# A change to a kernel

A Trainium2 kernel in Tile for eight cores. Each change is traced through the code before it is run; then its result is given, and at the end why.

## The inputs

From the reference program:

~~~python
D_MODEL = 1024
BATCH = 1
SEQ = 1024
DEPTH = 1
GRID_W = 64
CTX_LEN = 256
D_SSD = D_MODEL
SSD_HEADDIM = 64
SSD_HEADS = D_SSD // SSD_HEADDIM
SSD_GROUPS = 4
SSD_HEADS_PER_GROUP = SSD_HEADS // SSD_GROUPS
SSD_STATE = 128
CONV_W = 5
CHUNK = 128
CONV_DIM = D_SSD + 2 * SSD_GROUPS * SSD_STATE
D_FOURIER = D_MODEL // 2
FOURIER_GROUPS = 4
FOURIER_CH = D_FOURIER // FOURIER_GROUPS
D_MIX = D_SSD + D_FOURIER
D_PROJ = D_SSD + CONV_DIM + 2 * SSD_HEADS + D_FOURIER
N_EXPERT_GROUPS = 4
EXPERTS_PER_GROUP = 8
N_EXPERTS = N_EXPERT_GROUPS * EXPERTS_PER_GROUP
TOP_K_INNER = 2
D_EXPERT = D_MODEL // 2
EXPERT_BLOCK = 128
EPS = 1e-6
kernel_name = 'hybrid_ssd_fourier_hmoe_dit_block'
_drawn_inputs = setup_float32
def setup_float32(seed: int = 0) -> dict:
    key = jax.random.key(0)
    ks = jax.random.split(key, 26)
    f32 = jnp.float32
    def nrm(k, shape, scale):
        return jax.random.normal(k, shape, f32) * scale
    def gain(k, shape):
        return 1.0 + 0.05 * jax.random.normal(k, shape, f32)
    dt0 = jnp.exp(jax.random.uniform(ks[10], (DEPTH, 2, SSD_HEADS), f32,
                                     math.log(1e-3), math.log(1e-1)))
    dt_bias = dt0 + jnp.log(-jnp.expm1(-dt0))
    a_log = jnp.log(jax.random.uniform(ks[11], (DEPTH, 2, SSD_HEADS), f32, 1.0, 16.0))
    return {
        'x': nrm(ks[0], (BATCH, SEQ, D_MODEL), 1.0),
        'c': nrm(ks[1], (BATCH, D_MODEL), 1.0),
        'ctx': nrm(ks[2], (BATCH, CTX_LEN, D_MODEL), 1.0),
        'c_ctx': nrm(ks[3], (D_MODEL,), 1.0),
        'w_mod': nrm(ks[4], (DEPTH, D_MODEL, 6 * D_MODEL), D_MODEL ** -0.5),
        'b_mod': nrm(ks[5], (DEPTH, 6 * D_MODEL), 0.02),
        'norm1': gain(ks[6], (DEPTH, D_MODEL)),
        'w_in': nrm(ks[7], (DEPTH, D_MODEL, D_PROJ), D_MODEL ** -0.5),
        'conv_w': nrm(ks[8], (DEPTH, CONV_W, CONV_DIM), CONV_W ** -0.5),
        'conv_b': nrm(ks[9], (DEPTH, CONV_DIM), 0.02),
        'dt_bias': dt_bias,
        'a_log': a_log,
        'd_skip': gain(ks[12], (DEPTH, SSD_HEADS)),
        'ssd_norm': gain(ks[13], (DEPTH, D_SSD)),
        'w_four': nrm(ks[14], (DEPTH, FOURIER_GROUPS, FOURIER_CH, FOURIER_CH), FOURIER_CH ** -0.5),
        'w_out': nrm(ks[15], (DEPTH, D_MIX, D_MODEL), D_MIX ** -0.5),
        'norm2': gain(ks[16], (DEPTH, D_MODEL)),
        'w_rg': nrm(ks[17], (DEPTH, D_MODEL, N_EXPERT_GROUPS), D_MODEL ** -0.5),
        'b_rg': nrm(ks[18], (DEPTH, N_EXPERT_GROUPS), 0.01),
        'w_re': nrm(ks[19], (DEPTH, N_EXPERT_GROUPS, D_MODEL, EXPERTS_PER_GROUP), D_MODEL ** -0.5),
        'b_re': nrm(ks[20], (DEPTH, N_EXPERT_GROUPS, EXPERTS_PER_GROUP), 0.01),
        'w_eg': nrm(ks[21], (DEPTH, N_EXPERTS, D_MODEL, D_EXPERT), D_MODEL ** -0.5),
        'w_eu': nrm(ks[22], (DEPTH, N_EXPERTS, D_MODEL, D_EXPERT), D_MODEL ** -0.5),
        'w_ed': nrm(ks[23], (DEPTH, N_EXPERTS, D_EXPERT, D_MODEL), D_EXPERT ** -0.5),
        'final_norm': gain(ks[24], (D_MODEL,)),
    }
def setup_float32(seed=0):
    import zlib
    import numpy as np
    out = dict(_drawn_inputs(seed))
    spreads = {}
    factors = {'d_skip': 5.047, 'b_rg': 3.161, 'b_re': 3.959}
    for name, (base, spread) in spreads.items():
        noise = np.random.default_rng([zlib.crc32(name.encode()), seed]).standard_normal(out[name].shape)
        drawn = base * np.exp(spread * noise) if base else spread * noise
        out[name] = jnp.asarray(drawn.astype(out[name].dtype))
    for name, factor in factors.items():
        out[name] = (out[name] * factor).astype(out[name].dtype)
    return out
def setup_inputs():
    return {k: jnp.asarray(v).astype(jnp.bfloat16) for k, v in setup_float32(0).items()}
~~~

## The kernel

This version passes the check below. Parts that the changes do not touch are left out, as marked.

~~~python
import numpy as np
import ml_dtypes
import concourse.bass as bass
from concourse import mybir
BF = mybir.dt.bfloat16
F32 = mybir.dt.float32
I32 = mybir.dt.int32
AF = mybir.ActivationFunctionType
OP = mybir.AluOpType
GROUPS = [list(range(8))]
EPS = 1e-6
def input_shard_spec():
    return {}
def _dbg(tc, name, ap):
    pass
def _consts(nc):
# ... lines 17 to 32 left out
    small = nc.inline_tensor(mat, name="kconst")
# ... lines 34 to 36 left out
    dft = np.stack([np.cos(a2), np.sin(a2)], axis=1)
    dft = dft.reshape(8, 128, 2, 512).transpose(1, 0, 2, 3).reshape(128, 8 * 2 * 512).astype(bf)
# ... lines 39 to 43 left out
    vals = nc.inline_tensor(v.reshape(128, 128).astype(bf), name="kvals")
    idf = nc.inline_tensor(np.eye(128).astype(np.float32), name="kidf")
    return small, dftt, vals, idf
_ORDER = ["ident", "mle", "mge", "mgt", "mlt", "ones", "iota", "cosc", "sinc", "alt"]
def kernel(tc, ins, outs):
    nc = tc.nc
    pid = nc.partition_id()
    g2 = pid // 2
    small_d, dft_d, vals_d, idf_d = _consts(nc)
    out = outs[0]
    V, S, T, G, SY = nc.vector, nc.scalar, nc.tensor, nc.gpsimd, nc.sync
    x_d = ins["x"][0, :, :]
    ctx_d = ins["ctx"][0, :, :]
    wmod_d = ins["w_mod"][0, :, :].rearrange("(p k) c -> p k c", k=8)
# ... lines 58 to 69 stand in the diff
            n = 512 if dtype == F32 else 1024
        return ps.tile([128, n], dtype, tag="bank", name=name)
    X = mybir.AxisListType.X
    cst = pp.tile([128, 128 * len(_ORDER)], BF, name="cst")
    C = {k: cst[:, 128 * n:128 * (n + 1)] for n, k in enumerate(_ORDER)}
    rows = pp.tile([128, 8, 512], F32, name="rows")
    yT_all = pp.tile([128, 8, 128], BF, name="yT_all")
    fT_all = pp.tile([128, 9, 128], BF, name="fT_all")
    xm = pp.tile([128, 1024], BF, name="xm")
    wr = pp.tile([128, 8, 36], BF, name="wr")
    wr32 = pp.tile([128, 8, 36], F32, name="wr32")
    brow = pp.tile([128, 36], BF, name="brow")
# ... lines 82 to 115 stand in the diff
        SY.dma_start(out=wc[:, :, 128 * j:128 * (j + 1)], in_=win_d[:, :, bass.ds(wcol[j], 128)])
    xr = []
    for t in range(10):
        a = pe1.tile([128, 1024], BF, name="xr%d" % t)
# ... lines 120 to 167 stand in the diff
    G.dma_start(out=fnrow[:], in_=ins["final_norm"][:].unsqueeze(0).partition_broadcast(128).rearrange("p o d -> p (o d)"))
    G.dma_start(out=wr[:, :, 0:4], in_=ins["w_rg"][0, :, :].rearrange("(p k) e -> p k e", k=8))
    for g in range(4):
        G.dma_start(out=wr[:, :, 4 + 8 * g:12 + 8 * g], in_=ins["w_re"][0, g, :, :].rearrange("(p k) e -> p k e", k=8))
    G.dma_start(out=brow[:, 0:4], in_=ins["b_rg"][0:1, :].partition_broadcast(128).rearrange("p o d -> p (o d)"))
# ... lines 173 to 201 stand in the diff
        for i in range(n):
            t = n0 + i
            sq = sqs[t % 2]
            if t % 2 == 0:
                S.activation(sq[:], xr[t][:], AF.Square, accum_out=ss[:, i:i + 1])
            else:
                V.scalar_tensor_tensor(sq[:], xr[t][:], 1.0, xr[t][:], OP.mult, OP.mult, accum_out=ss[:, i:i + 1])
        V.tensor_scalar(ss[:, 0:n], ss[:, 0:n], 1.0 / 1024, EPS, OP.mult, OP.add)
# ... lines 210 to 216 stand in the diff
            for i in range(n):
                T.transpose(b[:, 128 * i:128 * (i + 1)], xr[n0 + i][:, 128 * k:128 * (k + 1)], C["ident"])
            dst = hT[:, k, 128 * n0:128 * (n0 + n)]
            if ev % 2 == 0:
                S.activation(dst, b[:, 0:128 * n], AF.Identity, scale=s1[:, v, k:k + 1], bias=b1[:, v, k:k + 1])
            else:
                V.tensor_scalar(dst, b[:, 0:128 * n], s1[:, v, k:k + 1], b1[:, v, k:k + 1], OP.mult, OP.add)
            ev += 1
    ab = p1.tile([128, 128], BF, name="ab")
# ... lines 226 to 232 left out
    b = bank(BF)
    for k in range(8):
        T.transpose(b[:, 128 * k:128 * (k + 1)], wf[:, k, :], C["ident"])
    V.tensor_copy(wfT[:], b[:].rearrange("p (k q) -> p k q", k=8))
    for hf in range(2):
        b = bank()
        for k in range(4):
            T.matmul(b[:, 128 * k:128 * (k + 1)], lhsT=wfT[:, 4 * hf + k, :], rhs=ab[:], start=True, stop=True)
        V.tensor_copy(wt[:, 4 * hf:4 * hf + 4, 0:128], b[:].rearrange("p (k q) -> p k q", k=4))
# ... lines 242 to 273 stand in the diff
        for k in range(8):
            T.matmul(b[:, 0:n], lhsT=wc[:, k, 128 * j:128 * (j + 1)], rhs=hT[:, k, o:o + n], start=(k == 0), stop=(k == 7))
        return b
    def proj_u(j, hf):
        b = proj(j, hf)
        if hf < 2:
# ... lines 280 to 290 stand in the diff
        for k in range(8):
            T.matmul(b[:, lo:132], lhsT=hT[:, k, 128 * t:128 * (t + 1)], rhs=wt[:, k, lo:132], start=(k == 0), stop=(k == 7))
# ... lines 293 to 316 stand in the diff
    V.tensor_scalar(na[:], na[:], -1.0, None, OP.mult)
    t1 = l1.tile([128, 40], F32, name="t1")
    t2 = l1.tile([128, 40], F32, name="t2")
    S.activation(t1[:], dtf, AF.Abs)
    S.activation(t1[:], t1[:], AF.Exp, scale=-1.0)
    S.activation(t1[:], t1[:], AF.Ln, bias=1.0)
    V.tensor_scalar(t2[:], dtf, 0.0, None, OP.max)
    dtv = l1.tile([128, 10, 4], F32, name="dtv")
    V.tensor_tensor(dtv[:].rearrange("p t d -> p (t d)"), t1[:], t2[:], OP.add)
    da = l1.tile([128, 10, 4], F32, name="da")
    V.tensor_tensor(da[:], dtv[:], na[:].unsqueeze(1).to_broadcast([128, 10, 4]), OP.mult)
    dah = l1.tile([128, 10, 4], BF, name="dah")
# ... lines 329 to 334 stand in the diff
        b = bank()
        bv = b[:, 0:20].rearrange("p (t h) -> p t h", h=2)
        T.matmul(bv, lhsT=C[m], rhs=dah[:, :, 2 * d:2 * d + 2], start=True, stop=False)
        T.matmul(bv, lhsT=C[m], rhs=dal[:, :, 2 * d:2 * d + 2], start=False, stop=True)
        S.activation(dec[:, :, 2 * d:2 * d + 2], bv, AF.Exp)
    b = bank()
    T.matmul(b[:, 0:40], lhsT=C["ones"], rhs=dah[:].rearrange("p t d -> p (t d)"), start=True, stop=False)
    T.matmul(b[:, 0:40], lhsT=C["ones"], rhs=dal[:].rearrange("p t d -> p (t d)"), start=False, stop=True)
    S.activation(tot[:].rearrange("p t d -> p (t d)"), b[:, 0:40], AF.Exp)
# ... lines 344 to 362 left out
    for d, order in ((0, [8, 9, 0, 1, 2, 3, 4, 5, 6, 7]), (1, [9, 8, 7, 6, 5, 4, 3, 2, 1, 0])):
        cur = None
        for i, t in enumerate(order):
# ... lines 366 to 369 left out
            sv = st[:, t, 128 * d:128 * (d + 1)].rearrange("p (h q) -> p h q", h=2)
# ... lines 371 to 373 left out
            nx = l2.tile([128, 2, 64], F32, name="hc%d" % d)
# ... lines 375 to 384 left out
    for k in range(8):
        T.matmul(bm[0:64, 0:2], lhsT=xab[:, k, 0:64], rhs=C["alt"][:, 0:2], start=(k == 0), stop=(k == 7))
    fe = l1.tile([64, 512], F32, name="fe")
    S.copy(fe[:], be[0:64, :])
    fs = f_send[:].rearrange("p s t -> p (s t)")
    V.tensor_tensor(fs[:, 0:512], fe[:], bo[0:64, :], OP.subtract)
    V.tensor_tensor(fs[:, 1023:512:-1], fe[:, 1:512], bo[0:64, 1:512], OP.add)
    V.tensor_copy(fs[:, 512:513], bm[0:64, 0:1])
    _dbg(tc, "four", fs)
    with tc.collective(replica_groups=GROUPS, shared_outs=[fT_all[:]], sems=1) as cl:
# ... lines 395 to 400 stand in the diff
    masks = cst[:, 128:384].rearrange("p (d l) -> p d l", d=2)
    for t in range(8):
        sl = slice(128 * t, 128 * (t + 1))
        b = bank()
        T.matmul(b[:, 0:128], lhsT=xl[:, 1, sl], rhs=xl[:, 2, sl], start=True, stop=True)
        cbm = l2.tile([128, 2, 128], BF, name="cbm")
        V.tensor_tensor(cbm[:], b[:, 0:128].unsqueeze(1).to_broadcast([128, 2, 128]), masks, OP.mult)
        R = l2.tile([128, 2, 2, 128], BF, name="R")
# ... lines 409 to 428 left out
        for h in range(2):
            o = yb[64 * h:64 * (h + 1), 0:128]
            for d in range(2):
                T.matmul(o, lhsT=xd[:, d, h, :], rhs=M[:, d, h, :], start=(d == 0), stop=False)
            for d in range(2):
                T.matmul(o, lhsT=hin[:, t, 2 * d + h, :], rhs=cs[:, 2 * d + h, :], start=False, stop=(d == 1))
        yv = l2.tile([128, 128], BF, name="yv")
        V.scalar_tensor_tensor(yv[:], xl[:, 0, sl], dskf[:], yb[:, 0:128], OP.mult, OP.add)
        V.tensor_tensor(y_send[:, t, :], yv[:], zs[:, sl], OP.mult)
    _dbg(tc, "y", y_send[:].rearrange("p t q -> p (t q)"))
# ... lines 439 to 466 stand in the diff
    r1 = q1.tile([128, 4], F32, name="r1")
    V.tensor_scalar(r1[:, 0:1], b[:, 0:1], 1.0 / 1024, EPS, OP.mult, OP.add)
    S.activation(r1[:, 0:1], r1[:, 0:1], AF.Ln)
    S.activation(r1[:, 0:1], r1[:, 0:1], AF.Exp, scale=-0.5)
    x1 = q1.tile([128, 1024], F32, name="x1")
    for hf in range(2):
        sl = slice(512 * hf, 512 * (hf + 1))
        bf_ = bank()
# ... lines 475 to 495 left out
    with tc.collective(replica_groups=GROUPS, shared_outs=[H2D[:, :]], sems=1) as cl:
        inc = cl.remote_dma_broadcast_einops(H2D[:, :], h2b[:], remote_sem=cl.sems[0], repeat="R p c -> S (R p) c")
        cl.wait_inc(cl.sems[0], inc, acquire=[H2D[:, :]])
    h2T = q0.tile([128, 8, 128], F32, name="h2T")
    h2v = h2[:].rearrange("p (q k) -> p q k", k=8)
    for hf in range(2):
# ... lines 502 to 519 left out
    sel = q1.tile([128, 8], F32, name="sel")
# ... lines 521 to 529 left out
    V.tensor_scalar(e1[:, 0, :], sel[:], mx[:, 0:1], gm[:, 5:6], OP.is_equal, OP.mult)
    V.tensor_scalar(e1[:, 1, :], sel[:], mx[:, 1:2], gm[:, 6:7], OP.is_equal, OP.mult)
    V.tensor_tensor(e1[:, 0, :], e1[:, 0, :], e1[:, 1, :], OP.add)
    gd = q1.tile([128, 4, 8], BF, name="gd")
    V.tensor_tensor(gd[:], oh[:].unsqueeze(2).to_broadcast([128, 4, 8]), e1[:, 0, :].unsqueeze(1).to_broadcast([128, 4, 8]), OP.mult)
    gall = q1.tile([128, 8, 32], BF, name="gall")
    with tc.collective(replica_groups=GROUPS, shared_outs=[gall[:]], sems=1) as cl:
        inc = cl.remote_dma_broadcast_einops(gall[:], gd[:].rearrange("p g e -> p (g e)"), remote_sem=cl.sems[0], repeat="R p f -> S p R f")
# ... lines 538 to 592 stand in the diff
    def index(col, pcol, vcol):
        b = bank()
        for r in range(8):
            P = q2.tile([128, 128], BF, name="P", bufs=4)
            V.tensor_scalar(P[:], C["iota"], pcol(r), None, OP.is_equal)
            T.matmul(b[:, 0:4], lhsT=P[:], rhs=vcol(r), start=(r == 0), stop=(r == 7))
# ... lines 599 to 606 stand in the diff
        G.indirect_dma_start(out=xg[:], out_offset=None, in_=H2D[:, :], in_offset=bass.IndirectOffsetOnAxis(ap=ii[:, col, 0:1], axis=0))
        return xg
    def up(xg, ws):
        wg, wu = ws["w_eg"], ws["w_eu"]
        b = bank(BF)
        for k in range(8):
            T.transpose(b[:, 128 * k:128 * (k + 1)], xg[:, 128 * k:128 * (k + 1)], C["ident"])
        xgT = q2.tile([128, 8, 128], BF, name="xgT")
        V.tensor_copy(xgT[:], b[:].rearrange("p (k q) -> p k q", k=8))
        bg, bu = bank(), bank()
        for bb, w in ((bg, wg), (bu, wu)):
            for j in range(4):
                for k in range(8):
                    T.matmul(bb[:, 128 * j:128 * (j + 1)], lhsT=w[:, k, 128 * j:128 * (j + 1)], rhs=xgT[:, k, :], start=(k == 0), stop=(k == 7))
        sg = q2.tile([128, 512], F32, name="sg")
        S.activation(sg[:], bg[:], AF.Silu)
# ... lines 623 to 665 stand in the diff
    sq3 = q3.tile([128, 512], BF, name="sq3")
    for hf in range(2):
# ... lines 668 to 674 stand in the diff
            T.matmul(b[:], lhsT=C["ident"], rhs=rcv[:, r, :], start=(r == 0), stop=(r == 7))
        tm = q3.tile([128, 512], F32, name="tm%d" % hf)
        V.tensor_tensor(tm[:], b[:], g2r[:, sl], OP.mult)
        V.tensor_tensor(x1[:, sl], x1[:, sl], tm[:], OP.add)
        S.activation(sq3[:], x1[:, sl], AF.Square, accum_out=r1[:, 2 + hf:3 + hf])
    V.tensor_tensor(r1[:, 2:3], r1[:, 2:3], r1[:, 3:4], OP.add)
    V.tensor_scalar(r1[:, 2:3], r1[:, 2:3], 1.0 / 1024, EPS, OP.mult, OP.add)
    S.activation(r1[:, 2:3], r1[:, 2:3], AF.Ln)
# ... lines 683 to 685 left out
    with tc.collective(replica_groups=GROUPS, shared_outs=[oall[:]], sems=1) as cl:
        inc = cl.remote_dma_broadcast_einops(oall[:], ob[:], remote_sem=cl.sems[0], repeat="R p f -> S p R f")
        cl.wait_inc(cl.sems[0], inc, acquire=[oall[:]])
    SY.dma_start(out=out[0, :, :].rearrange("(r p) d -> p r d", p=128), in_=oall[:])
    es.close()
~~~

## The check

Each version is built for the chip and then run in the instruction-level simulator with its race detector on. The run must end, and the outputs must be finite and agree with the reference within bounds. A version can fail by a data race, a semaphore race, a deadlock, NaN or inf, wrong values, a read of memory that it has not written, or a refusal by the build. The simulator fills memory that was never written with NaN and refuses most reads of bytes that still belong to an earlier tile. Tile gives a tile its slot at its first write; tiles of one tag take their slots in the order in which the code first writes them, while other ready work may be reordered; a deadlock over slots is found when the kernel is built.

## Change 1, to the kernel above

~~~diff
--- before.py
+++ after.py
@@ -58,12 +58,10 @@
     win_d = ins["w_in"][0, :, :].rearrange("(k p) c -> p k c", p=128)
     bmod_d = ins["b_mod"]
     H2D = nc.dram_tensor("h2_all", [1024, 1024], BF)
-    YD = [nc.dram_tensor("y_part%d" % i, [1024, 512], BF) for i in range(2)]
+    YD = [nc.dram_tensor("y_part%d" % i, [1152, 512], BF) for i in range(2)]
     from contextlib import ExitStack
     es = ExitStack()
     pp = es.enter_context(tc.tile_pool(name="pp", bufs=1))
-    wo = ExitStack()
-    pwo = wo.enter_context(tc.tile_pool(name="pwo", bufs=1, side="right"))
     ps = es.enter_context(tc.psum_pool(name="ps", bufs=8))
     def bank(dtype=F32, n=None, name="bank"):
         if n is None:
@@ -82,34 +80,38 @@
     fnrow = pp.tile([128, 1024], BF, name="fnrow")
     vals = pp.tile([128, 8, 4, 4], BF, name="vals")
     idf = pp.tile([128, 128], F32, name="idf")
-    wout = pwo.tile([128, 8, 1024], BF, name="wout")
-    woutf = pwo.tile([128, 4, 1024], BF, name="woutf")
-    pw01 = es.enter_context(tc.tile_pool(name="pw01", bufs=2))
-    pwd0 = es.enter_context(tc.tile_pool(name="pwd0", bufs=1))
-    def wtile(pool, kind):
-        a = 4 if kind == "w_ed" else 8
-        return pool.tile([128, a, 4096 // a], BF, tag=kind, name=kind)
-    def wload(w, kind, e):
+    KINDS = (("w_eg", 8), ("w_eu", 8), ("w_ed", 4))
+    def wtiles(pool):
+        return {kind: pool.tile([128, a, 4096 // a], BF, tag=kind, name=kind) for kind, a in KINDS}
+    def wload(w, kind, e, eng=None):
         sv = ins[kind][0, :, :, :].rearrange("e (k p) f -> e p k f", p=128)
-        SY.dma_start(out=w[:], in_=sv[bass.ds(e, 1), :, :, :].rearrange("e p k f -> (e p) k f"))
-        return w
+        (eng or SY).dma_start(out=w, in_=sv[bass.ds(e, 1), :, :, :].rearrange("e p k f -> (e p) k f"))
+    def wload3(w, e):
+        for kind, _ in KINDS:
+            wload(w[kind][:], kind, e)
+    pwA = es.enter_context(tc.tile_pool(name="pwA", bufs=1))
+    pwo = es.enter_context(tc.tile_pool(name="pwo", bufs=1))
+    wout = pwo.tile([128, 8, 1024], BF, tag="big", name="wout")
+    woutf = pwo.tile([128, 4, 1024], BF, tag="small", name="woutf")
     pa = ExitStack()
     p1 = pa.enter_context(tc.tile_pool(name="p1", bufs=1))
+    hh = ExitStack()
+    ph = hh.enter_context(tc.tile_pool(name="ph", bufs=1, side="right"))
     pe = ExitStack()
     pe1 = pe.enter_context(tc.tile_pool(name="pe1", bufs=1))
     sqs = [pe1.tile([128, 1024], BF, name="sq%d" % i) for i in range(2)]
     cc = pe1.tile([128, 8, 2], BF, name="cc")
     SY.dma_start(out=cc[:, :, 0], in_=ins["c"][0, :].rearrange("(p k) -> p k", k=8))
-    SY.dma_start(out=cc[:, :, 1], in_=ins["c_ctx"][:].rearrange("(p k) -> p k", k=8))
+    S.dma_start(out=cc[:, :, 1], in_=ins["c_ctx"][:].rearrange("(p k) -> p k", k=8))
     wmA = pe1.tile([128, 8, 256], BF, name="wmA")
     SY.dma_start(out=wmA[:], in_=wmod_d[:, :, bass.ds(pid * 256, 256)])
-    S.dma_start(out=cst[:], in_=small_d[:, :])
     bA = pe1.tile([128, 2], BF, name="bA")
     S.dma_start(out=bA[:], in_=bmod_d[0, bass.ds(pid * 256, 256)].rearrange("(c p) -> p c", p=128))
+    S.dma_start(out=cst[:], in_=small_d[:, :])
     n1 = pe1.tile([128, 8], BF, name="n1")
     S.dma_start(out=n1[:], in_=ins["norm1"][0, :].rearrange("(k p) -> p k", p=128))
-    wc = p1.tile([128, 8, 512], BF, name="wc")
-    wt = p1.tile([128, 8, 132], BF, name="wt")
+    wc = ph.tile([128, 8, 512], BF, name="wc")
+    wt = ph.tile([128, 8, 132], BF, name="wt")
     wf = pe1.tile([128, 8, 128], BF, name="wf")
     wcol = [pid * 128 + 1024, g2 * 128 + 2048, g2 * 128 + 2560, pid * 128]
     def wcload(j):
@@ -120,48 +122,52 @@
         src = x_d[128 * t:128 * (t + 1), :] if t < 8 else ctx_d[128 * (t - 8):128 * (t - 7), :]
         SY.dma_start(out=a[:], in_=src)
         xr.append(a)
-        if t == 3:
+        if t == 7:
             wcload(0)
-        if t == 7:
-            wcload(1)
-    wcload(2)
     SY.dma_start(out=wf[:], in_=win_d[:, :, bass.ds(g2 * 128 + 3104, 128)])
+    wcload(1)
     for d in range(2):
         SY.dma_start(out=wt[:, :, 128 + 2 * d:130 + 2 * d], in_=win_d[:, :, bass.ds(pid * 2 + 3072 + 16 * d, 2)])
+    wcload(2)
     wcload(3)
     w4 = p1.tile([128, 64], BF, name="w4")
     G.dma_start(out=w4[:], in_=ins["w_four"][0, :, :, :].rearrange("g c d -> (g c) d")[bass.ds(g2 * 128, 128), bass.ds((pid % 2) * 64, 64)])
     cw = p1.tile([128, 5, 3], BF, name="cw")
     cb_ = p1.tile([128, 3], BF, name="cb_")
     choff = [pid * 128, g2 * 128 + 1024, g2 * 128 + 1536]
-    for j in range(3):
+    for j in range(2):
         G.dma_start(out=cw[:, :, j], in_=ins["conv_w"][0, :, bass.ds(choff[j], 128)].rearrange("k p -> p k"))
         G.dma_start(out=cb_[:, j:j + 1], in_=ins["conv_b"][0, bass.ds(choff[j], 128)].rearrange("(p o) -> p o", o=1))
+    sf = pe1.tile([128, 8, 2], F32, name="sf")
+    sc_ = p1.tile([128, 8, 2, 2], BF, name="sc_")
+    S.activation(sf[:], cc[:], AF.Silu)
+    V.tensor_copy(sc_[:, :, 0, :], sf[:])
+    V.tensor_tensor(sc_[:, :, 1, :], sf[:], sc_[:, :, 0, :], OP.subtract)
+    mA = pe1.tile([128, 2, 2], F32, name="mA")
+    for c in range(2):
+        b = bank()
+        for k in range(8):
+            T.matmul(b[:, 0:4], lhsT=wmA[:, k, 128 * c:128 * (c + 1)], rhs=sc_[:, k, :, :].rearrange("p a v -> p (a v)"), start=(k == 0), stop=(k == 7))
+        V.tensor_scalar(mA[:, c, :], b[:, 0:2], bA[:, c:c + 1], None, OP.add)
+        V.tensor_tensor(mA[:, c, :], mA[:, c, :], b[:, 2:4], OP.add)
+    modA = pe1.tile([128, 8, 4], F32, name="modA")
+    with tc.collective(replica_groups=GROUPS, shared_outs=[modA[:]], sems=1) as cl:
+        inc = cl.remote_dma_broadcast_einops(modA[:], mA[:].rearrange("p c v -> p (c v)"), remote_sem=cl.sems[0], repeat="R p f -> S p R f")
+        cl.wait_inc(cl.sems[0], inc, acquire=[modA[:]])
     alog = p1.tile([128, 2, 2], BF, name="alog")
     dtb = p1.tile([128, 2, 2], BF, name="dtb")
+    G.dma_start(out=dtb[:], in_=ins["dt_bias"][0:1, :, bass.ds(pid * 2, 2)].partition_broadcast(128).rearrange("p o d h -> p (o d) h"))
     G.dma_start(out=alog[:], in_=ins["a_log"][0:1, :, bass.ds(pid * 2, 2)].partition_broadcast(128).rearrange("p o d h -> p (o d) h"))
-    G.dma_start(out=dtb[:], in_=ins["dt_bias"][0:1, :, bass.ds(pid * 2, 2)].partition_broadcast(128).rearrange("p o d h -> p (o d) h"))
+    j = 2
+    G.dma_start(out=cw[:, :, j], in_=ins["conv_w"][0, :, bass.ds(choff[j], 128)].rearrange("k p -> p k"))
+    G.dma_start(out=cb_[:, j:j + 1], in_=ins["conv_b"][0, bass.ds(choff[j], 128)].rearrange("(p o) -> p o", o=1))
     dsk = p1.tile([128, 1], BF, name="dsk")
     for h in range(2):
         G.dma_start(out=dsk[64 * h:64 * (h + 1), :], in_=ins["d_skip"][0:1, bass.ds(pid * 2 + h, 1)].partition_broadcast(64).rearrange("p o d -> p (o d)"))
-    wmB = pe1.tile([128, 8, 512], BF, name="wmB")
-    SY.dma_start(out=wmB[:], in_=wmod_d[:, :, bass.ds(pid * 512 + 2048, 512)])
-    bBr = pe1.tile([128, 512], BF, name="bBr")
-    SY.dma_start(out=bBr[:], in_=bmod_d[0:1, bass.ds(pid * 512 + 2048, 512)].partition_broadcast(128).rearrange("p o d -> p (o d)"))
+    snw = p1.tile([128, 8], BF, name="snw")
     n2row = p1.tile([128, 1024], BF, name="n2row")
-    zero = pe1.tile([128, 512], BF, name="zero")
+    zero = p1.tile([128, 512], BF, name="zero")
     G.memset(zero[:], 0.0)
-    for i in range(2):
-        for j in range(2):
-            G.dma_start(out=YD[i][512 * j:512 * (j + 1), :].rearrange("(p a) c -> p a c", p=128), in_=zero[:].unsqueeze(1).to_broadcast([128, 4, 512]))
-    SY.dma_start(out=wout[:], in_=ins["w_out"][0, 0:1024, :].rearrange("(k p) c -> p k c", p=128))
-    SY.dma_start(out=woutf[:], in_=ins["w_out"][0, 1024:1536, :].rearrange("(k p) c -> p k c", p=128))
-    W = [{} for _ in range(6)]
-    for g in range(2):
-        for kind in ("w_eg", "w_eu"):
-            W[g][kind] = wload(wtile(pw01, kind), kind, pid + 8 * g)
-    W[0]["w_ed"] = wload(wtile(pwd0, "w_ed"), "w_ed", pid)
-    snw = p1.tile([128, 8], BF, name="snw")
     G.dma_start(out=snw[:], in_=ins["ssd_norm"][0, :].rearrange("(k p) -> p k", p=128))
     G.dma_start(out=xm[:], in_=x_d[bass.ds(pid * 128, 128), :])
     G.dma_start(out=n2row[:], in_=ins["norm2"][0:1, :].partition_broadcast(128).rearrange("p o d -> p (o d)"))
@@ -173,29 +179,13 @@
     G.dma_start(out=brow[:, 4:36], in_=ins["b_re"][0:1, :, :].partition_broadcast(128).rearrange("p o g e -> p (o g e)"))
     G.dma_start(out=vals[:], in_=vals_d[:, :].rearrange("p (r g v) -> p r g v", r=8, g=4))
     G.dma_start(out=idf[:], in_=idf_d[:, :])
-    sf = pe1.tile([128, 8, 2], F32, name="sf")
-    sc_ = pe1.tile([128, 8, 2, 2], BF, name="sc_")
-    S.activation(sf[:], cc[:], AF.Silu)
-    V.tensor_copy(sc_[:, :, 0, :], sf[:])
-    V.tensor_tensor(sc_[:, :, 1, :], sf[:], sc_[:, :, 0, :], OP.subtract)
-    mA = pe1.tile([128, 2, 2], F32, name="mA")
-    for c in range(2):
-        b = bank()
-        for k in range(8):
-            T.matmul(b[:, 0:4], lhsT=wmA[:, k, 128 * c:128 * (c + 1)], rhs=sc_[:, k, :, :].rearrange("p a v -> p (a v)"), start=(k == 0), stop=(k == 7))
-        V.tensor_scalar(mA[:, c, :], b[:, 0:2], bA[:, c:c + 1], None, OP.add)
-        V.tensor_tensor(mA[:, c, :], mA[:, c, :], b[:, 2:4], OP.add)
-    modA = pe1.tile([128, 8, 4], F32, name="modA")
-    with tc.collective(replica_groups=GROUPS, shared_outs=[modA[:]], sems=1) as cl:
-        inc = cl.remote_dma_broadcast_einops(modA[:], mA[:].rearrange("p c v -> p (c v)"), remote_sem=cl.sems[0], repeat="R p f -> S p R f")
-        cl.wait_inc(cl.sems[0], inc, acquire=[modA[:]])
+    wmB = ph.tile([128, 8, 512], BF, name="wmB")
+    SY.dma_start(out=wmB[:], in_=wmod_d[:, :, bass.ds(pid * 512 + 2048, 512)])
+    bBr = ph.tile([128, 512], BF, name="bBr")
+    SY.dma_start(out=bBr[:], in_=bmod_d[0:1, bass.ds(pid * 512 + 2048, 512)].partition_broadcast(128).rearrange("p o d -> p (o d)"))
     s1 = pe1.tile([128, 2, 8], F32, name="s1")
     b1 = pe1.tile([128, 2, 8], F32, name="b1")
-    mv = modA[:].rearrange("p r (c v) -> p r c v", v=2)
-    for v in range(2):
-        V.scalar_tensor_tensor(s1[:, v, :].rearrange("p (r c) -> p r c", c=2), mv[:, 4:8, :, v], 1.0, n1[:].rearrange("p (r c) -> p r c", c=2), OP.add, OP.mult)
-        V.tensor_copy(b1[:, v, :].rearrange("p (r c) -> p r c", c=2), mv[:, 0:4, :, v])
-    hT = p1.tile([128, 8, 1280], BF, name="hT")
+    hT = ph.tile([128, 8, 1280], BF, name="hT")
     ev = 0
     for n0, n in ((0, 4), (4, 4), (8, 2)):
         ss = pe1.tile([128, 4], F32, name="ss%d" % n0)
@@ -210,7 +200,12 @@
         S.activation(ss[:, 0:n], ss[:, 0:n], AF.Ln)
         S.activation(ss[:, 0:n], ss[:, 0:n], AF.Exp, scale=-0.5)
         for i in range(n):
-            (G if i % 2 == 1 else V).tensor_scalar(xr[n0 + i][:], xr[n0 + i][:], ss[:, i:i + 1], None, OP.mult)
+            V.tensor_scalar(xr[n0 + i][:], xr[n0 + i][:], ss[:, i:i + 1], None, OP.mult)
+        if n0 == 0:
+            mv = modA[:].rearrange("p r (c v) -> p r c v", v=2)
+            for v in range(2):
+                V.scalar_tensor_tensor(s1[:, v, :].rearrange("p (r c) -> p r c", c=2), mv[:, 4:8, :, v], 1.0, n1[:].rearrange("p (r c) -> p r c", c=2), OP.add, OP.mult)
+                V.tensor_copy(b1[:, v, :].rearrange("p (r c) -> p r c", c=2), mv[:, 0:4, :, v])
         v = 0 if n0 < 8 else 1
         for k in range(8):
             b = bank(BF)
@@ -242,32 +237,36 @@
     dg = p1.tile([128, 3, 5, 128], BF, name="dg")
     cwf = p1.tile([128, 5, 3], F32, name="cwf")
     cbf = p1.tile([128, 3], F32, name="cbf")
-    G.tensor_copy(cwf[:], cw[:])
-    G.tensor_copy(cbf[:], cb_[:])
-    for j in range(3):
+    def taps(j):
+        V.tensor_copy(cwf[:, :, j], cw[:, :, j])
+        V.tensor_copy(cbf[:, j:j + 1], cb_[:, j:j + 1])
         for k in range(5):
-            G.tensor_scalar(dg[:, j, k, :], C["ident"], cwf[:, k, j:j + 1], None, OP.mult)
-    scb = pe1.tile([128, 2, 8, 128], BF, name="scb")
+            V.tensor_scalar(dg[:, j, k, :], C["ident"], cwf[:, k, j:j + 1], None, OP.mult)
+    pe.close()
+    pl = ExitStack()
+    l1 = pl.enter_context(tc.tile_pool(name="l1", bufs=1, reuse_waits="tile"))
+    l2 = pl.enter_context(tc.tile_pool(name="l2", bufs=2, reuse_waits="tile"))
+    dft = l1.tile([128, 8, 2, 512], BF, name="dft")
     for a in range(2):
-        G.tensor_copy(scb[:, a, :, :], sc_[:, :, a, 0:1].to_broadcast([128, 8, 128]))
-    b = bank()
-    for k in range(8):
-        for a in range(2):
-            T.matmul(b[:], lhsT=scb[:, a, k, :], rhs=wmB[:, k, :], start=(k + a == 0), stop=(k + a == 8))
-    mB = pe1.tile([128, 512], F32, name="mB")
-    V.tensor_tensor(mB[:], b[:], bBr[:], OP.add)
-    with tc.collective(replica_groups=GROUPS, shared_outs=[rows[:]], sems=1) as cl:
-        inc = cl.remote_dma_broadcast_einops(rows[:], mB[:], remote_sem=cl.sems[0], repeat="R p f -> S p R f")
-        cl.wait_inc(cl.sems[0], inc, acquire=[rows[:]])
+        SY.dma_start(out=dft[:, :, a, :], in_=dft_d[:, :].rearrange("p (k t l) -> p k t l", k=8, t=2)[:, :, a, :])
+    W = [wtiles(pwA)]
+    SY.dma_start(out=wout[:], in_=ins["w_out"][0, 0:1024, :].rearrange("(k p) c -> p k c", p=128))
+    SY.dma_start(out=woutf[:], in_=ins["w_out"][0, 1024:1536, :].rearrange("(k p) c -> p k c", p=128))
+    wload3(W[0], pid)
+    for i in range(2):
+        for j in range(2):
+            SY.dma_start(out=YD[i][512 * j:512 * (j + 1), :].rearrange("(p a) c -> p a c", p=128), in_=zero[:].unsqueeze(1).to_broadcast([128, 4, 512]))
     xab = p1.tile([128, 8, 128], BF, name="xab")
     dtr = p1.tile([128, 10, 4], F32, name="dtr")
-    ul = p1.tile([128, 3, 1028], BF, name="ul")
-    uc = p1.tile([128, 2, 260], BF, name="uc")
-    G.memset(ul[:, :, 0:2], 0.0)
-    G.memset(ul[:, :, 1026:1028], 0.0)
-    G.memset(uc[:, :, 0:2], 0.0)
-    G.memset(uc[:, :, 258:260], 0.0)
+    ul = ph.tile([128, 3, 1028], BF, name="ul")
+    uc = ph.tile([128, 2, 260], BF, name="uc")
+    for j in range(3):
+        V.memset(ul[:, j, 0:2], 0.0)
+        V.memset(ul[:, j, 1026:1028], 0.0)
+    V.memset(uc[:, :, 0:2], 0.0)
+    V.memset(uc[:, :, 258:260], 0.0)
     zs = p1.tile([128, 1024], BF, name="zs")
+    xl = l1.tile([128, 3, 1280], BF, name="xl")
     def proj(j, hf):
         b = bank()
         o, n = (512 * hf, 512) if hf < 2 else (1024, 256)
@@ -280,11 +279,17 @@
             V.tensor_copy(ul[:, j, 2 + 512 * hf:2 + 512 * (hf + 1)], b[:])
         else:
             V.tensor_copy(uc[:, j, 2:258], b[:, 0:256])
-    for hf in range(2):
-        for j in range(3):
+    def conv(j, hf):
+        b = bank()
+        o, n = (512 * hf, 512) if hf < 2 else (1024, 256)
+        for k in range(5):
+            src = ul[:, j, 512 * hf + k:512 * hf + k + 512] if hf < 2 else uc[:, j, k:k + 256]
+            T.matmul(b[:, 0:n], lhsT=dg[:, j, k, :], rhs=src, start=(k == 0), stop=(k == 4))
+        S.activation(xl[:, j, o:o + n], b[:, 0:n], AF.Silu, bias=cbf[:, j:j + 1])
+    for j in range(2):
+        for hf in range(3):
             proj_u(j, hf)
-    proj_u(0, 2)
-    proj_u(1, 2)
+        taps(j)
     for t in [8, 9, 0, 1, 2, 3, 4, 5, 6, 7]:
         b = bank()
         lo = 0 if t < 8 else 128
@@ -293,24 +298,6 @@
         if t < 8:
             S.copy(xab[:, t, :], b[:, 0:128])
         V.tensor_tensor(dtr[:, t, :], b[:, 128:132], dtb[:].rearrange("p d h -> p (d h)"), OP.add)
-    pe.close()
-    pl = ExitStack()
-    l1 = pl.enter_context(tc.tile_pool(name="l1", bufs=1, reuse_waits="tile"))
-    l2 = pl.enter_context(tc.tile_pool(name="l2", bufs=2, reuse_waits="tile"))
-    dft = l1.tile([128, 8, 2, 512], BF, name="dft")
-    SY.dma_start(out=dft[:, :, 0, :], in_=dft_d[:, :].rearrange("p (k t l) -> p k t l", k=8, t=2)[:, :, 0, :])
-    SY.dma_start(out=dft[:, :, 1, :], in_=dft_d[:, :].rearrange("p (k t l) -> p k t l", k=8, t=2)[:, :, 1, :])
-    xl = l1.tile([128, 3, 1280], BF, name="xl")
-    for j, hf in ((0, 0), (1, 0), (0, 1), (1, 1), (0, 2), (1, 2), (2, 0), (2, 1)):
-        b = bank()
-        o, n = (512 * hf, 512) if hf < 2 else (1024, 256)
-        for k in range(5):
-            src = ul[:, j, 512 * hf + k:512 * hf + k + 512] if hf < 2 else uc[:, j, k:k + 256]
-            T.matmul(b[:, 0:n], lhsT=dg[:, j, k, :], rhs=src, start=(k == 0), stop=(k == 4))
-        S.activation(xl[:, j, o:o + n], b[:, 0:n], AF.Silu, bias=cbf[:, j:j + 1])
-    for hf in range(2):
-        b = proj(3, hf)
-        S.activation(zs[:, 512 * hf:512 * (hf + 1)], b[:], AF.Silu)
     dtf = dtr[:].rearrange("p t d -> p (t d)")
     na = l1.tile([128, 4], F32, name="na")
     S.activation(na[:], alog[:].rearrange("p d h -> p (d h)"), AF.Exp)
@@ -329,6 +316,31 @@
     V.tensor_copy(dah[:], da[:])
     dal = l1.tile([128, 10, 4], BF, name="dal")
     V.tensor_tensor(dal[:], da[:], dah[:], OP.subtract)
+    for j in range(2):
+        for hf in range(3):
+            conv(j, hf)
+    proj_u(2, 0)
+    proj_u(2, 1)
+    taps(2)
+    for hf in range(2):
+        conv(2, hf)
+    for hf in range(2):
+        b = proj(3, hf)
+        S.activation(zs[:, 512 * hf:512 * (hf + 1)], b[:], AF.Silu)
+    b = bank()
+    for k in range(8):
+        for a in range(2):
+            T.matmul(b[:], lhsT=sc_[:, k, a, 0:1].to_broadcast([128, 128]), rhs=wmB[:, k, :], start=(k + a == 0), stop=(k + a == 8))
+    mB = ph.tile([128, 512], F32, name="mB")
+    V.tensor_tensor(mB[:], b[:], bBr[:], OP.add)
+    with tc.collective(replica_groups=GROUPS, shared_outs=[rows[:]], sems=1) as cl:
+        inc = cl.remote_dma_broadcast_einops(rows[:], mB[:], remote_sem=cl.sems[0], repeat="R p f -> S p R f")
+        cl.wait_inc(cl.sems[0], inc, acquire=[rows[:]])
+    hh.close()
+    pwB = es.enter_context(tc.tile_pool(name="pwB", bufs=2, side="right", reuse_waits="tile"))
+    for g in range(1, 3):
+        W.append(wtiles(pwB))
+        wload3(W[g], pid + 8 * g)
     dec = l1.tile([128, 10, 4], F32, name="dec")
     tot = l1.tile([128, 10, 4], F32, name="tot")
     for d, m in ((0, "mgt"), (1, "mlt")):
@@ -395,6 +407,14 @@
         inc = cl.remote_dma_broadcast_einops(fT_all[0:64, 1:9, :], f_send[:], remote_sem=cl.sems[0], rearrange="R p S t -> S p R t")
         inc += cl.remote_dma_broadcast_einops(fT_all[64:128, 0:8, :], f_send[:], remote_sem=cl.sems[0], rearrange="R p S t -> S p R t")
         cl.wait_inc(cl.sems[0], inc, acquire=[fT_all[:]])
+    snf = l1.tile([128, 8], F32, name="snf")
+    V.tensor_copy(snf[:], snw[:])
+    for k in range(8):
+        V.tensor_scalar(wout[:, k, :], wout[:, k, :], snf[:, k:k + 1], None, OP.mult)
+    V.tensor_copy(wr32[:], wr[:])
+    rw = rows[:].rearrange("p (w h) c -> p w (h c)", w=4)
+    g1r, sh2r, G2r, g2r = (rw[:, w, :] for w in range(4))
+    V.scalar_tensor_tensor(G2r, G2r, 1.0, n2row[:], OP.add, OP.mult)
     y_send = l1.tile([128, 8, 128], BF, name="y_send")
     dskf = l1.tile([128, 1], F32, name="dskf")
     V.tensor_copy(dskf[:], dsk[:])
@@ -439,28 +459,18 @@
     with tc.collective(replica_groups=GROUPS, shared_outs=[yT_all[:]], sems=1) as cl:
         inc = cl.remote_dma_broadcast_einops(yT_all[:], y_send[:], remote_sem=cl.sems[0], rearrange="R p S t -> S p R t")
         cl.wait_inc(cl.sems[0], inc, acquire=[yT_all[:]])
-    snf = l1.tile([128, 8], F32, name="snf")
-    V.tensor_copy(snf[:], snw[:])
-    for k in range(8):
-        V.tensor_scalar(wout[:, k, :], wout[:, k, :], snf[:, k:k + 1], None, OP.mult)
-    V.tensor_copy(wr32[:], wr[:])
-    rw = rows[:].rearrange("p (w h) c -> p w (h c)", w=4)
-    g1r, sh2r, G2r, g2r = (rw[:, w, :] for w in range(4))
-    V.scalar_tensor_tensor(G2r, G2r, 1.0, n2row[:], OP.add, OP.mult)
     pl.close()
     pa.close()
-    pw23 = es.enter_context(tc.tile_pool(name="pw23", bufs=3, reuse_waits="tile"))
-    pwd = es.enter_context(tc.tile_pool(name="pwd", bufs=5, reuse_waits="tile"))
-    W[1]["w_ed"] = wload(wtile(pwd, "w_ed"), "w_ed", pid + 8)
-    for g in range(2, 4):
-        for kind in ("w_eg", "w_eu"):
-            W[g][kind] = wload(wtile(pw23, kind), kind, pid + 8 * g)
-        W[g]["w_ed"] = wload(wtile(pwd, "w_ed"), "w_ed", pid + 8 * g)
+    pwC = es.enter_context(tc.tile_pool(name="pwC", bufs=1, reuse_waits="tile"))
+    W.append(wtiles(pwC))
     qr = ExitStack()
     q0 = qr.enter_context(tc.tile_pool(name="q0", bufs=1, side="right", reuse_waits="tile"))
     q1 = es.enter_context(tc.tile_pool(name="q1", bufs=1, reuse_waits="tile"))
     ysq = q0.tile([128, 8, 128], BF, name="ysq")
     S.activation(ysq[:], yT_all[:], AF.Square)
+    for kind, a in KINDS:
+        S.copy(W[3][kind][:, 0, 0:1], ysq[:, 0, 0:1])
+    wload3(W[3], pid + 24)
     b = bank()
     for k in range(8):
         T.matmul(b[:, 0:2], lhsT=ysq[:, k, :], rhs=C["ones"][:, 0:2], start=(k == 0), stop=(k == 7))
@@ -538,55 +548,28 @@
         cl.wait_inc(cl.sems[0], inc, acquire=[gall[:]])
     _dbg(tc, "gall", gall[:])
     qr.close()
-    wo.close()
     qs = ExitStack()
     q2 = qs.enter_context(tc.tile_pool(name="q2", bufs=2, side="right", reuse_waits="tile"))
     gl = q1.tile([128, 8, 4], F32, name="gl")
     V.tensor_copy(gl[:], gall[:].rearrange("p r (g j) -> p r g j", j=8)[:, :, :, bass.ds(pid, 1)].rearrange("p r g o -> p r (g o)"))
     V.tensor_copy(vals[:, :, :, 3], gl[:])
-    mk = q1.tile([128, 8, 4], BF, name="mk")
-    V.tensor_scalar(mk[:], gl[:], 0.0, None, OP.is_gt)
-    pm = q1.tile([128, 8, 4], BF, name="pm")
-    V.memset(pm[:, 0, :], 0.0)
-    for r in range(1, 8):
-        V.tensor_tensor(pm[:, r, :], pm[:, r - 1, :], mk[:, r - 1, :], OP.add)
-    b = bank()
-    T.matmul(b[:, 0:32], lhsT=C["mlt"], rhs=mk[:].rearrange("p r g -> p (r g)"), start=True, stop=False)
-    T.matmul(b[:, 0:32], lhsT=C["ones"], rhs=pm[:].rearrange("p r g -> p (r g)"), start=False, stop=True)
-    pos = q1.tile([128, 8, 4], F32, name="pos")
-    posf = pos[:].rearrange("p r g -> p (r g)")
-    V.scalar_tensor_tensor(posf, mk[:].rearrange("p r g -> p (r g)"), -16384.0, b[:, 0:32], OP.mult, OP.add)
-    V.tensor_scalar(posf, posf, 16384.0, None, OP.add)
-    _dbg(tc, "pos", pos[:])
-    b = bank()
-    T.matmul(b[:, 0:4], lhsT=C["ones"], rhs=pm[:, 7, :], start=True, stop=False)
-    T.matmul(b[:, 0:4], lhsT=C["ones"], rhs=mk[:, 7, :], start=False, stop=True)
-    cnt = q1.tile([128, 4], F32, name="cnt")
-    V.tensor_copy(cnt[:], b[:, 0:4])
-    th = q1.tile([128, 4, 7], F32, name="th")
-    i7 = C["iota"][:, 0:7].unsqueeze(1).to_broadcast([128, 4, 7])
-    V.tensor_scalar(cnt[:], cnt[:], -1.0, 1.0 / 128, OP.add, OP.mult)
-    V.tensor_scalar(cnt[:], cnt[:], -1.0, None, OP.add)
-    V.tensor_tensor(th[:], cnt[:].unsqueeze(2).to_broadcast([128, 4, 7]), i7, OP.is_ge)
-    ex = q1.tile([128, 4], F32, name="ex")
-    V.tensor_reduce(ex[:], th[:], axis=mybir.AxisListType.X, op=OP.add)
-    cu = q1.tile([128, 4], F32, name="cu")
-    V.tensor_copy(cu[:, 0:1], ex[:, 0:1])
-    for g in range(1, 4):
-        V.tensor_tensor(cu[:, g:g + 1], cu[:, g - 1:g], ex[:, g:g + 1], OP.add)
-    cm = q1.tile([128, 7, 3], F32, name="cm")
-    V.tensor_tensor(cm[:], C["iota"][:, 0:7].unsqueeze(2).to_broadcast([128, 7, 3]), cu[:, 0:3].unsqueeze(1).to_broadcast([128, 7, 3]), OP.is_ge)
-    tb = q1.tile([128, 8, 2], F32, name="tb")
-    V.memset(tb[:], 0.0)
-    V.tensor_reduce(tb[:, 0:7, 0:1], cm[:], axis=mybir.AxisListType.X, op=OP.add)
-    V.tensor_tensor(cm[:], cm[:], ex[:, 0:3].unsqueeze(1).to_broadcast([128, 7, 3]), OP.mult)
-    V.tensor_reduce(tb[:, 0:7, 1:2], cm[:], axis=mybir.AxisListType.X, op=OP.add)
-    V.tensor_tensor(tb[:, 0:7, 1], tb[:, 0:7, 1], C["iota"][:, 0:7], OP.subtract)
-    V.tensor_scalar(tb[:, 0:7, 1], tb[:, 0:7, 1], 128.0, -128.0, OP.mult, OP.add)
-    V.tensor_scalar(tb[:, 7, 0:1], cu[:, 3:4], 2.0, None, OP.max)
-    tbi = q1.tile([128, 8, 2], I32, name="tbi")
-    V.tensor_copy(tbi[:], tb[:])
-    NB = 6
+    nrow = q1.tile([128, 1], F32, name="nrow")
+    V.tensor_scalar(nrow[:], vals[:, 0, 0, 0:1], -1.0, -1024.0, OP.mult, OP.add)
+    def positions(gates, n, nm):
+        mk = q1.tile([128, 8, n], BF, name="mk" + nm)
+        V.tensor_scalar(mk[:], gates, 0.0, None, OP.is_gt)
+        pm = q1.tile([128, 8, n], BF, name="pm" + nm)
+        V.memset(pm[:, 0, :], 0.0)
+        for r in range(1, 8):
+            V.tensor_tensor(pm[:, r, :], pm[:, r - 1, :], mk[:, r - 1, :], OP.add)
+        b = bank()
+        T.matmul(b[:, 0:8 * n], lhsT=C["mlt"], rhs=mk[:].rearrange("p r g -> p (r g)"), start=True, stop=False)
+        T.matmul(b[:, 0:8 * n], lhsT=C["ones"], rhs=pm[:].rearrange("p r g -> p (r g)"), start=False, stop=True)
+        pos = q1.tile([128, 8, n], F32, name="pos" + nm)
+        posf = pos[:].rearrange("p r g -> p (r g)")
+        V.scalar_tensor_tensor(posf, mk[:].rearrange("p r g -> p (r g)"), -16384.0, b[:, 0:8 * n], OP.mult, OP.add)
+        return pos
+    NB = 5
     inf = q1.tile([128, NB, 4], F32, name="inf")
     ix = q1.tile([128, NB, 2], F32, name="ix")
     ii = q1.tile([128, NB, 2], I32, name="ii")
@@ -599,8 +582,8 @@
         V.tensor_copy(inf[:, col, :], b[:, 0:4])
     def finish(a, n):
         V.scalar_tensor_tensor(ix[:, a:a + n, 0], inf[:, a:a + n, 1], 128.0, inf[:, a:a + n, 0], OP.mult, OP.add)
-        V.scalar_tensor_tensor(ix[:, a:a + n, 1], inf[:, a:a + n, 2], -4096.0, ix[:, a:a + n, 0], OP.mult, OP.add)
-        V.tensor_scalar(ix[:, a:a + n, 1], ix[:, a:a + n, 1], 4096.0, None, OP.add)
+        V.scalar_tensor_tensor(ix[:, a:a + n, 1], inf[:, a:a + n, 2], nrow[:], ix[:, a:a + n, 0], OP.mult, OP.add)
+        V.tensor_scalar(ix[:, a:a + n, 1], ix[:, a:a + n, 1], nrow[:], None, OP.subtract)
         V.tensor_copy(ii[:, a:a + n, :], ix[:, a:a + n, :])
     def gather(col):
         xg = q2.tile([128, 1024], BF, name="xg", bufs=3)
@@ -623,43 +606,94 @@
         ha = q2.tile([128, 4, 128], BF, name="ha", bufs=NB)
         V.tensor_tensor(ha[:].rearrange("p j q -> p (j q)"), sg[:], bu[:], OP.mult)
         return ha
-    def down(col, ha, ws, hf):
+    def down(col, ha, ws, hf, add):
         b = bank()
         for j in range(4):
             T.matmul(b[:], lhsT=ha[:, j, :], rhs=ws["w_ed"][:, j, 512 * hf:512 * (hf + 1)], start=(j == 0), stop=(j == 3))
-        yo = q2.tile([128, 512], BF, name="yo", bufs=3)
+        yo = q2.tile([128, 512], BF, name="yo", bufs=5)
         S.activation(yo[:], b[:], AF.Copy, scale=inf[:, col, 3:4])
-        G.indirect_dma_start(out=YD[hf][:, :], out_offset=bass.IndirectOffsetOnAxis(ap=ii[:, col, 1:2], axis=0), in_=yo[:], in_offset=None, bounds_check=1023, oob_is_err=False)
+        kw = dict(compute_op=OP.add) if add else {}
+        return G.indirect_dma_start(out=YD[hf][:, :], out_offset=bass.IndirectOffsetOnAxis(ap=ii[:, col, 1:2], axis=0), in_=yo[:], in_offset=None, **kw)
+    pos = positions(gl[:], 4, "s")
+    V.tensor_scalar(pos[:], pos[:], 16384.0, None, OP.add)
     for g in range(4):
         index(g, lambda r: pos[:, r, g:g + 1], lambda r: vals[:, r, g, :])
-    finish(0, 4)
-    def flex_index(col, iv, gi):
-        px = q2.tile([128, 8], F32, name="px")
-        V.tensor_scalar(px[:].unsqueeze(2), pos[:, :, bass.ds(gi, 1)], tb[:, bass.ds(iv, 1), 1] if not isinstance(iv, int) else tb[:, iv, 1:2], None, OP.add)
-        vx = q2.tile([128, 8, 4], BF, name="vx")
-        V.tensor_copy(vx[:].unsqueeze(2), vals[:, :, bass.ds(gi, 1), :])
-        index(col, lambda r: px[:, r:r + 1], lambda r: vx[:, r, :])
-        finish(col, 1)
+        finish(g, 1)
     XG = [gather(g) for g in range(2)]
-    ge_ = [nc.values_load(tbi[0:1, i, 0:1], engines=[mybir.EngineType.SP, mybir.EngineType.DVE], min_val=0, max_val=3) for i in range(2)]
-    nex = nc.values_load(tbi[0:1, 7, 0:1], min_val=2, max_val=7)
-    for i in range(2):
-        flex_index(4 + i, i, ge_[i])
-    for kind in ("w_eg", "w_eu"):
-        W[4][kind] = wload(wtile(pw23, kind), kind, ge_[0] * 8 + pid)
-    W[4]["w_ed"] = wload(wtile(pwd, "w_ed"), "w_ed", ge_[0] * 8 + pid)
+    mka = q1.tile([128, 8, 32], BF, name="mka")
+    V.tensor_scalar(mka[:], gall[:], 0.0, None, OP.is_gt)
+    b = bank()
+    for r in range(8):
+        T.matmul(b[:, 0:32], lhsT=C["ones"], rhs=mka[:, r, :], start=(r == 0), stop=(r == 7))
+    cnt = q1.tile([128, 32], F32, name="cnt")
+    V.tensor_scalar(cnt[:], b[:, 0:32], -129.0, 1.0 / 128, OP.add, OP.mult)
+    th = q1.tile([128, 32, 7], F32, name="th")
+    V.tensor_tensor(th[:], cnt[:].unsqueeze(2).to_broadcast([128, 32, 7]), C["iota"][:, 0:7].unsqueeze(1).to_broadcast([128, 32, 7]), OP.is_ge)
+    ex = q1.tile([128, 32], F32, name="ex")
+    V.tensor_reduce(ex[:], th[:], axis=X, op=OP.add)
+    cu = ex
+    for i, st_ in enumerate((1, 2, 4, 8, 16)):
+        nx = q1.tile([128, 32], F32, name="cu%d" % i)
+        V.tensor_copy(nx[:, 0:st_], cu[:, 0:st_])
+        V.tensor_tensor(nx[:, st_:32], cu[:, st_:32], cu[:, 0:32 - st_], OP.add)
+        cu = nx
+    pidf = q1.tile([128, 1], F32, name="pidf")
+    V.tensor_copy(pidf[:], C["iota"][:, bass.ds(pid, 1)])
+    def flex(it):
+        nm = "x%d" % it
+        fx = q1.tile([128, 8], F32, name="fx" + nm)
+        V.tensor_scalar(fx[:, 0:1], pidf[:], 8.0 * it, None, OP.add)
+        cm = q1.tile([128, 2, 32], F32, name="cm" + nm)
+        V.tensor_scalar(cm[:, 0, :], cu[:], fx[:, 0:1], None, OP.is_le)
+        V.tensor_tensor(cm[:, 1, :], cm[:, 0, :], ex[:], OP.mult)
+        V.tensor_reduce(fx[:, 1:3], cm[:], axis=X, op=OP.add)
+        ei = q1.tile([128, 2], I32, name="ei" + nm)
+        V.tensor_scalar(fx[:, 3:4], fx[:, 1:2], 31.0, None, OP.min)
+        V.tensor_copy(fx[:, 4:5], cu[:, 31:32])
+        V.tensor_copy(ei[:], fx[:, 3:5])
+        er = nc.values_load(ei[0:1, 0:1], engines=[mybir.EngineType.SP], min_val=0, max_val=31)
+        big = pwo.tile([128, 2, 8, 512], BF, tag="big", name="wgu" + nm)
+        sml = pwo.tile([128, 4, 1024], BF, tag="small", name="wd" + nm)
+        ws = {"w_eg": big[:, 0, :, :], "w_eu": big[:, 1, :, :], "w_ed": sml[:]}
+        for kind, _ in KINDS:
+            wload(ws[kind], kind, er)
+        sel1 = q1.tile([128, 32], F32, name="sel" + nm)
+        V.tensor_scalar(sel1[:], C["iota"][:, 0:32], fx[:, 1:2], None, OP.is_equal)
+        gx = q1.tile([128, 8, 32], F32, name="gx" + nm)
+        V.tensor_tensor(gx[:], gall[:], sel1[:].unsqueeze(1).to_broadcast([128, 8, 32]), OP.mult)
+        gs = q1.tile([128, 8, 1], F32, name="gs" + nm)
+        V.tensor_reduce(gs[:].rearrange("p r o -> p (r o)"), gx[:], axis=X, op=OP.add)
+        vx = q1.tile([128, 8, 4], BF, name="vx" + nm)
+        V.tensor_copy(vx[:], vals[:, :, 0, :])
+        V.tensor_copy(vx[:, :, 3:4], gs[:])
+        px = positions(gs[:], 1, nm)
+        V.tensor_tensor(fx[:, 5:6], fx[:, 2:3], fx[:, 0:1], OP.subtract)
+        V.tensor_scalar(fx[:, 5:6], fx[:, 5:6], 128.0, 16384.0 - 128.0, OP.mult, OP.add)
+        V.tensor_scalar(px[:], px[:], fx[:, 5:6], None, OP.add)
+        index(4, lambda r: px[:, r, :], lambda r: vx[:, r, :])
+        finish(4, 1)
+        return ws, ei
+    ws, ei = flex(0)
+    W.append(ws)
     HA = []
     for i in range(NB):
         if i >= 2:
             XG.append(gather(i))
         HA.append(up(XG[i], W[i]))
-        if i == 0:
-            for kind in ("w_eg", "w_eu"):
-                W[5][kind] = wload(wtile(pw01, kind), kind, ge_[1] * 8 + pid)
-            W[5]["w_ed"] = wload(wtile(pwd, "w_ed"), "w_ed", ge_[1] * 8 + pid)
     for hf in range(2):
+        ds_ = []
         for i in range(NB):
-            down(i, HA[i], W[i], hf)
+            d = down(i, HA[i], W[i], hf, i == 4)
+            if i < 4:
+                for e in ds_:
+                    tc.declare_no_dep(d.ins, e.ins, reason="rows of different tokens")
+            ds_.append(d)
+    nex = nc.values_load(ei[0:1, 1:2], min_val=0, max_val=16)
+    with tc.If(nex > 8):
+        ws, _ = flex(1)
+        ha = up(gather(4), ws)
+        for hf in range(2):
+            down(4, ha, ws, hf, True)
     qs.close()
     q3 = es.enter_context(tc.tile_pool(name="q3", bufs=1, side="right", reuse_waits="tile"))
     ob = q3.tile([128, 1024], BF, name="ob")
@@ -668,7 +702,7 @@
         sl = slice(512 * hf, 512 * (hf + 1))
         rcv = q3.tile([128, 8, 512], BF, name="rcv%d" % hf)
         with tc.collective(replica_groups=GROUPS, shared_outs=[rcv[:]], sems=1) as cl:
-            inc = cl.remote_dma_broadcast_einops(rcv[:], YD[hf][:, :], remote_sem=cl.sems[0], rearrange="R (S t) d -> S t R d")
+            inc = cl.remote_dma_broadcast_einops(rcv[:], YD[hf][0:1024, :], remote_sem=cl.sems[0], rearrange="R (S t) d -> S t R d")
             cl.wait_inc(cl.sems[0], inc, acquire=[rcv[:]])
         b = bank()
         for r in range(8):
~~~

### Trace

1. Diff, in order.
- `YD` grows from 1024 to 1152 rows.
- Pool `pwA` takes expert weights, `pwo` tags `big` and `small` take `wout` and `woutf`, and right pool `ph` takes `wc`, `wt`, `wmB`, `bBr`, `hT`, `ul`, `uc` and `mB`.
- Load order changes; `sc_` and `zero` move to `p1`, and the modA collective comes earlier.
- The convolution is restructured around `taps(j)` and `conv(j, hf)`. `scb` is replaced by a broadcast lhsT.
- `pwB`, `pwC` and `wload3` hold the expert weights.
- `positions`, `nrow`, `flex`, the accumulating scatter, `declare_no_dep` and one `If` replace the table of two flexible blocks.
- The `rcv` collective reads `YD[hf][0:1024, :]`.

2. Early names. Does anything read before it is written? `sc_` comes from `sf`, which comes from `cc`, loaded on SY and S. `s1` and `b1` are now written inside `if n0 == 0`, after `modA` and before the first evacuation that uses them. `cw` column 2 is loaded before `taps(2)`. These are data dependences that Tile tracks. Nothing is missing.

3. Broadcast stationary: `lhsT=sc_[:, k, a, 0:1].to_broadcast([128, 128])`. The partition dimension steps one row and the free step is 0. The TensorE page of the Trainium skill gives fast weight load a column step range of -1,023 to 1,024, which includes 0. First trip k=0, a=0 has start; last trip k=7, a=1 gives k+a=8, so stop is right, and the only start is at sum 0. Legal.

4. Convolution. `proj_u(0, 0)` writes `ul[:, 0, 2:514]`, and `conv(0, 0)` reads 0 to 515, which also needs `proj_u(0, 1)`; that is traced before any `conv`. At j=2 only hf 0 and 1 are projected and convolved, so `uc` needs only two rows. The halos 0:2 and 1026:1028 are memset for each j. Complete.

5. Pools. `pe.close()` precedes `l1` and `l2` on the left; all uses of `xr` and `modA` are traced before it. `hh.close()` comes after the last reads of `hT`, `wmB` and `mB`, and then `pwB` opens on the right. `q0`, `q2` and `q3` stack above it. Tag `big`: `wout` is 8*1024*2 = 16384 bytes and `wgu` is 2*8*512*2 = 16384 bytes. The first write of `wgux0` follows the reads of `wout` in the output projection (lines left out), and that of `wgux1` follows `up` and `down` of block 4. No later tile is needed to free an earlier one. The total space cannot be formed from the printed lines.

6. Flexible block arithmetic. A count of 129 gives (129-129)/128 = 0, so ex = 1; a count of 1024 gives 6.99, so ex = 7. The prefix steps 1, 2, 4, 8, 16 are correct. For block f, the expert index is the number of `cu <= f`, and the skipped blocks sum to `fx[:, 2:3]`. A chosen token starts at pos-16384, and adding 128*(skipped-f)+16384-128 leaves pos-128*(1+f-skipped), as wanted. An idle core gets expert 32, clamped to 31 for the weights, while `sel1` is zero; all positions then stay far above 127. Finite and empty.

7. Row index. `nrow` is -vals-1024; from `inf[..., 1]*128+inf[..., 0]`, column 0 reads as the row in a tile, though the constant's lines are left out. A used slot (`inf[..., 2]`=1) gives nrow+ix-nrow = token. An empty slot gives 0+0-nrow = 1024+p. With p at most 127, the largest row is 1151, inside 1152. So one scatter names each dump row once, and the removed `bounds_check` is not missed for range.

8. Are scatters of the same `hf` disjoint, as `tc.declare_no_dep(d.ins, e.ins, reason="rows of different tokens")` claims? Real rows: `gd` is `oh` times `e1`, one group per token, and this core's four static experts `pid + 8*g` lie in different groups. So no token row is shared.

9. Dump rows under the same declaration. Block 0 with n0 tokens writes rows 1024+n0 to 1151, and block 1 with n1 tokens writes rows 1024+n1 to 1151 of the same `YD[0]`. There are 2048 assignments over 32 experts, a mean of 64 per expert, so upper slots are commonly empty in more than one block. Slot 127, for instance, is empty in both unless one holds 128 tokens. Both then write row 1151 of `YD[0]`.

10. Does another wait order them? First trip hf=0: i=0 uses yo slot 0, i=1 slot 1, i=2 slot 2, i=3 slot 3 and i=4 slot 4, since `bufs=5`. No slot is recycled within one `hf`; at hf=1, i=0 waits for slot 0, but that scatter writes `YD[1]`. Block 1's `yo` depends on its own matmuls and activation, not on scatter 0 landing. All are issued from G, and the DMA page states that two DMAs through the same engine are not ordered without a wait on the completion semaphore. The declaration removes that wait. The bytes written are zeros from a zero gate, so the values agree, but the two writes are unordered.

11. Block 4: `compute_op=OP.add`, and the guard `if i < 4` leaves its dependences on the earlier four scatters intact, so overlap on real rows is ordered. What does it read on dump rows? Zeroing covers only `512 * j:512 * (j + 1)`, that is rows 0 to 1023. Row 1024+p has a value only if some static block had slot p empty. On a core whose flexible block is idle, all 128 dump rows are read and modified; row 1024 was written only if a static expert had no tokens. So zero is likely added to unwritten bytes as well. These rows are not sent, since the collective reads 0:1024.

12. The `If`. `nex` comes from `ei`, and `flex(1)` rewrites `inf`, `ix` and `ii` column 4 after the scatters that used them. Tracked dependences cover this; no cycle appears.

13. Weighing. Routing arithmetic and pools hold up on the printed lines. The earliest fault is the pair of static scatters that meet on rows 1024 and up with their dependence removed; it precedes the accumulate of step 11, whose unwritten read ranks second. The doubt is whether the detector resolves indirect row addresses, or treats one software queue as ordered. The forecast is a data race in DRAM.

Verdict before the run: it fails with a data race (chance of passing: 36 in 100).

### Result

The version failed with a data race.

~~~text
concourse.bass_interp.WorkerRaceCondition: Worker process crashed during simulation: 1 (exit code 1), 2 (exit code 1), 3 (exit code 1), 4 (exit code 1), 5 (exit code 1), 6 (exit code 1), 7 (exit code 1), 8 (exit code 1)
Worker 1 raised bass_rust.RaceCondition: Single-core race (core 0)
WRITE(y_part0) without proper synchronization with prior op WRITE(y_part0) that updates DMASW5_88 to 64, but this WRITE only waited on DMASW5_88 >= 48. Both are SDMA packets (numbered per (queue, engine) ring, over the whole run, in the order their producers registered them): prior is packet #29 on SWDGE queue 0 (qPoolDynamic) engine 0; current is packet #30 on SWDGE queue 0 (qPoolDynamic) engine 0: same ring (engine 0), but no packet from #29 up to (not including) #30 carries DMB or WB, and a bit on the later packet itself orders nothing before it. Remedy: DMB or WB on the earlier packet (or  [cut]
Prior Instruction I-2185 :  PL DMACopy wait:S[Activation_88]>=112 out=[dt.bfloat16@y_part0_set:[[512, 1152], [1, 512]]] in=[dt.bfloat16@yo_2181_set:[[512, 128], [1, 512]], dt.int32@ii_1496_set+1:[[10, 128], [1, 1]], R[Pool_last_index_2183]] queue=qPoolDynamic mode=Copy oob_is_err=True cce_op=AluOpType.bypass single_packet=False ant_dge_precooked=False  update:S[DMASW5_88]+=16 layer=timed_kernel
Current Instruction I-2195 :  PL DMACopy wait:S[Activation_88]>=113 out=[dt.bfloat16@y_part0_set:[[512, 1152], [1, 512]]] in=[dt.bfloat16@yo_2191_set:[[512, 128], [1, 512]], dt.int32@ii_1496_set+3:[[10, 128], [1, 1]], R[Pool_last_index_2193]] queue=qPoolDynamic mode=Copy oob_is_err=True cce_op=AluOpType.bypass single_packet=False ant_dge_precooked=False  update:S[DMASW6_88]+=16 layer=timed_kernel
~~~

## Why change 1 failed

Another version passed the same check. Against the failing version:

~~~diff
--- before.py
+++ after.py
@@ -612,7 +612,7 @@
             T.matmul(b[:], lhsT=ha[:, j, :], rhs=ws["w_ed"][:, j, 512 * hf:512 * (hf + 1)], start=(j == 0), stop=(j == 3))
         yo = q2.tile([128, 512], BF, name="yo", bufs=5)
         S.activation(yo[:], b[:], AF.Copy, scale=inf[:, col, 3:4])
-        kw = dict(compute_op=OP.add) if add else {}
+        kw = dict(compute_op=OP.add) if add else dict(bounds_check=1023, oob_is_err=False)
         return G.indirect_dma_start(out=YD[hf][:, :], out_offset=bass.IndirectOffsetOnAxis(ap=ii[:, col, 1:2], axis=0), in_=yo[:], in_offset=None, **kw)
     pos = positions(gl[:], 4, "s")
     V.tensor_scalar(pos[:], pos[:], 16384.0, None, OP.add)
~~~

The message names two writes of `y_part0`, I-2185 and I-2195. Their index operands are `ii_1496_set+1` and `+3`, columns 0 and 1 of `ii`, so they are static blocks 0 and 1 at hf=0.

In `finish`, an empty slot gets 0 - `nrow` = 1024+p, a row that `YD` now holds. Two experts that both leave slot p empty therefore both write row 1024+p. `tc.declare_no_dep(d.ins, e.ins, reason="rows of different tokens")` removes the edge between them; each instruction's printed wait is on Activation alone, and by the message I-2195 is covered for DMASW5_88 only up to 48, where 64 is needed. The deciding rule is on the DMA page and in the message: the writes of two packets of one ring are not ordered without a wait or barrier.

In the earlier passing kernel, empty slots went to row 4096 and `bounds_check=1023, oob_is_err=False` dropped them; it had no such declaration either.

The repair restores that check for static blocks, so rows 1024 and up are not written by them. That removes the second write, a cure, and makes the declared reason true of what lands.

On a chip the order would be just as loose, but both writes carry zeros from a zero gate, and only `YD[hf][0:1024, :]` is sent. By the code no output changes: only the checker objects (not run).

The trace in hindsight. The forecast was right. Steps 7 to 10 decided it: dump rows 1024+p, shared empty slots, no `yo` reuse among five slots, and the wait removed by the declaration. 

The two runs together settle step 13's doubt. The message shows that two writes on one software ring are not treated as ordered, and the repaired version passes with the declaration still in place, so the detector does resolve indirect rows. Step 11's second fault, zero added to dump rows that nothing wrote, remains in the passing version, where static blocks no longer write those rows at all; the check did not report it.

Steps 5 and 7 rest partly on left-out lines (the output projection and the constant behind `vals`), as does `oh` in step 8.

To carry over. When scatters are declared independent because their real rows differ, compute where the padding slots land too: dump rows that two scatters share inside the tensor make the declaration false unless a bounds check drops them.
